# A change to a kernel

A Trainium2 kernel in raw Bass. Each change is traced through the code before it is run; then its result is given, and at the end why.

## The inputs

From the reference program:

~~~python
D_MODEL = 1024
BATCH = 1
SEQ = 128
DEPTH = 2
DEC_BATCH = 1
DEC_SEQ = 128
PAST_LEN = 128
GRID_W = 64
NORM_EPS = 1e-6
MLA_HEADS = 4
MLA_NOPE = 128
MLA_ROPE = 64
MLA_V = 128
Q_LORA = 384
KV_LORA = 256
ROPE_BASE = 10000.0
MLA_SCALE = (MLA_NOPE + MLA_ROPE) ** -0.5
Q_BLOCK = 128
GDN_HEADS = 4
GDN_DK = 64
GDN_DV = 64
GDN_CONV = 3
GDN_CHUNK = 64
RWKV_HEADS = 4
RWKV_N = 64
RWKV_W_LORA = 64
RWKV_A_LORA = 64
RWKV_G_LORA = 128
RWKV_GN_EPS = 64e-5
N_EXPERTS = 64
TOP_K = 8
N_GROUPS = 8
TOPK_GROUPS = 4
D_EXPERT = 256
D_SHARED = 256
ROUTE_SCALE = 2.5
MOE_BLOCK = 128
MLA_W = MLA_HEADS * MLA_V
GDN_QK = GDN_HEADS * GDN_DK
GDN_W = GDN_HEADS * GDN_DV
RWKV_W = RWKV_HEADS * RWKV_N
MIX_W = MLA_W + GDN_W + RWKV_W
GDN_CONV_CH = 2 * GDN_QK + GDN_W
P_MLA = Q_LORA + KV_LORA + MLA_ROPE
P_GDN = GDN_CONV_CH + GDN_W + 4 * GDN_HEADS
P_RWKV = 3 * RWKV_W + 2 * RWKV_W_LORA + 2 * RWKV_A_LORA + RWKV_G_LORA
P_IN = P_MLA + P_GDN + P_RWKV
~~~

The reference program's inputs, by name, type and shape:

~~~text
x_prompt: float32 [1, 128, 1024]
x_sample: float32 [1, 128, 1024]
cache_mla_ckv: float32 [1, 2, 128, 256]
cache_mla_kpe: float32 [1, 2, 128, 64]
state_gdn: float32 [1, 2, 2, 4, 64, 64]
state_rwkv: float32 [1, 2, 2, 4, 64, 64]
c: float32 [1, 1024]
c_ctx: float32 [1024]
ada_w: float32 [2, 1024, 6144]
ada_b: float32 [2, 6144]
norm1: float32 [2, 1024]
w_in: float32 [2, 1024, 2896]
mla_q_norm: float32 [2, 384]
mla_w_uq: float32 [2, 384, 768]
mla_kv_norm: float32 [2, 256]
mla_w_ukv: float32 [2, 256, 1024]
gdn_conv: float32 [2, 3, 768]
gdn_a_log: float32 [2, 2, 4]
gdn_dt_bias: float32 [2, 2, 4]
gdn_norm: float32 [2, 64]
rwkv_mu_prev: float32 [2, 1152]
rwkv_mu_next: float32 [2, 1152]
rwkv_w0: float32 [2, 2, 256]
rwkv_w2: float32 [2, 2, 64, 256]
rwkv_a0: float32 [2, 2, 256]
rwkv_a2: float32 [2, 2, 64, 256]
rwkv_g2: float32 [2, 128, 256]
rwkv_k_k: float32 [2, 256]
rwkv_k_a: float32 [2, 256]
rwkv_r_k: float32 [2, 4, 64]
rwkv_gn_w: float32 [2, 256]
rwkv_gn_b: float32 [2, 256]
w_out: float32 [2, 1024, 1024]
norm2: float32 [2, 1024]
moe_router: float32 [2, 1024, 64]
moe_bias: float32 [2, 64]
moe_w_gu: float32 [2, 64, 1024, 512]
moe_w_down: float32 [2, 64, 256, 1024]
shared_w_gu: float32 [2, 1024, 512]
shared_w_down: float32 [2, 256, 1024]
norm_f: float32 [1024]
~~~

## The kernel

This version passes the check below. Parts that the changes do not touch are left out, as marked.

~~~python
from contextlib import ExitStack
import numpy as np
import concourse.bass as bass
from concourse import mybir
F32 = mybir.dt.float32
I32 = mybir.dt.int32
BF16 = mybir.dt.bfloat16
U32 = mybir.dt.uint32
ALU = mybir.AluOpType
ACT = mybir.ActivationFunctionType
AX = mybir.AxisListType.X
T = 128
# ... lines 13 to 24 left out
P_MLA = QL + KVL + ROPE
Z_G = P_MLA
Z_GATE = Z_G + 3 * HEADS * N
Z_AB = Z_GATE + HEADS * N
Z_R = Z_AB + 4 * HEADS
# ... lines 30 to 41 left out
MORE = TOP_K * 2 * T // CAP
# ... lines 43 to 45 left out
NOWHERE = 2 * T
LEVELS = 6
CONV = 384
SHIFTED = [Z_G + CONV * c for c in range(2)] + [Z_R + CONV * c for c in range(3)]
# ... lines 50 to 56 stand in the diff
    CW += _w
def constants():
# ... lines 59 to 65 stand in the diff
    c["cos"] = np.stack([np.cos(ang)] * 2, 2).reshape(T, ROPE)
    c["sin"] = np.stack([-np.sin(ang), np.sin(ang)], 2).reshape(T, ROPE)
    i, j = np.arange(8)[:, None], np.arange(8)[None, :]
    c["iota"] = np.arange(2 * T + CAP)[None, :] + 0 * p
    c["index"] = 1 + np.arange(EXPERTS)[None, :] + 0 * p
    c["before"] = np.broadcast_to((j < i).reshape(1, 64), (T, 64))
    for k in range(LEVELS):
        L = 1 << k
        m = (p // (2 * L) == f // (2 * L)) & (p // L % 2 == 0) & (f // L % 2 == 1)
        for d, mask in enumerate((m, m.T)):
            c[f"level{k}_{d}"] = np.concatenate([mask[64 * b:64 * b + 64, 64 * b:64 * b + 64] for b in range(2)])
    c["far"] = -BIG * (p == f)
    c["eye"] = p % 64 == np.arange(64)[None, :]
    return np.concatenate([np.asarray(c[n], np.float32).reshape(T, -1) for n in CONSTS], 1)
# ... lines 80 to 94 stand in the diff
    both = [(g, b) for g in range(2) for b in range(2)]
    t = [(("T1", kind, g, b), "A") for g, b in both]
# ... lines 97 to 105 left out
def plan(l):
# ... lines 107 to 110 left out
    for c in range(ZC):
        t += [(("z", c, g), "A") for g in range(2)]
        t += [(("modT",) + turning, "V")] if turning else []
        turning = None
        for la, j, q in chunk_parts(l, c):
# ... lines 116 to 125 stand in the diff
    t += [(("v", b), "V") for b in range(3)] + [(("half", l, 2, 1), "V")]
    t += [(("score", g, h), "A") for g, h in ATTEND[0:2]] + [(("modT", l, 2), "V")]
    for i, (g, h) in enumerate(ATTEND):
# ... lines 129 to 153 left out
class Tiles:
    def __init__(self):
        self.order, self.index, self.who, self.rank, self.start, self.used = [], [], [], [], [], []
        total, used = 0, {"V": 0, "A": 0}
        for l in range(LAYERS):
# ... lines 159 to 163 left out
            self.index.append({n: i for i, (n, _) in enumerate(names)})
            assert len(self.index[l]) == len(names)
# ... lines 166 to 171 left out
    def bank(self, l, name):
        return self.index[l][name] % 8
    def filled(self, l, name):
        return self.start[l] + self.index[l][name] + 1
    def emptied(self, l, name):
        return self.rank[l][name]
def pieces(l):
# ... lines 179 to 184 left out
    return [(w, i % SLOTS) for i, w in enumerate(p)] + [(w, i % 2) for i, w in enumerate(spare)] + \
# ... lines 186 to 188 left out
assert all(p[-12 if ahead_parts(l) else -8][1] == 0 for l, p in enumerate(PIECES))
# ... lines 190 to 194 left out
def parts_used(l, piece):
    la, j, q = piece[1:]
    before = [(a, b) for a in range(LAYERS) for b in range(3) if (a, b) < (la, j)]
    return sum(len(counted(*p)) for p in before) + counted(la, j).index(q) + 1
def index_of(l, what):
    return [w for w, _ in PIECES[l]].index(what)
# ... lines 201 to 208 left out
def ring_pieces(l, s):
    return ring_in_at(l, max(i for i, p in enumerate(PIECES[l]) if p[1] == s))
DOWN_LAYER = [16 * EXPERTS // SLOTS + 16 * PAIRS_MORE * (s < 2) + 16 * (s == 3) for s in range(SLOTS)]
def build(nc, a, consts, outs):
    tiles = Tiles()
    def shared_banks(l):
        early = [tiles.bank(l, ("route", g)) for g in range(2)]
        rest = [n for n in range(8) if n not in early + [tiles.bank(l, ("pos",))]]
        return rest[0:4] + early + rest[4:5]
    y_prompt, y_sample, new_ckv, new_kpe, new_gdn, new_rwkv = outs
    with ExitStack() as ctx:
        def sb(name, n, parts=128):
            return ctx.enter_context(nc.sbuf_tensor(name, [parts, n], F32))
        def sem(name):
            return ctx.enter_context(nc.semaphore(name))
        ring = [sb(f"ring{s}", 4096) for s in range(SLOTS)]
        W1 = sb("W1", 8192)
# ... lines 226 to 228 left out
        HT = sb("hT", KD * 2 * T)
# ... lines 230 to 235 left out
        def cst(name, parts=128):
            o, w = CONSTS[name]
            return C[0:parts, o:o + w]
        def many(ap, *dims):
            p, n = ap.shape
            return ap.rearrange("p (a n) -> p a n", a=1).to_broadcast([p, dims[0], n])
# ... lines 242 to 246 left out
        ident = cst("ident")
# ... lines 248 to 253 left out
        for name, w in [("q_norm", QL), ("kv_norm", KVL), ("gdn_norm", N), ("w0", 512), ("a0", 512), ("k_k", 256),
# ... lines 255 to 258 left out
        small_src = {"q_norm": a["mla_q_norm"], "kv_norm": a["mla_kv_norm"], "gdn_norm": a["gdn_norm"],
                     "w0": a["rwkv_w0"].rearrange("l d c -> l (d c)"), "a0": a["rwkv_a0"].rearrange("l d c -> l (d c)"),
# ... lines 261 to 277 left out
        bias_rows = W1[0:32, 2560:3072]
# ... lines 279 to 283 left out
        egc = sm["egs"][:, 0:16].rearrange("p (d g h) -> p d g h", d=2, g=2)
        egs = sm["egs"][:, 16:32].rearrange("p (d g h) -> p d g h", d=2, g=2)
# ... lines 286 to 292 stand in the diff
                        ("qpe", 512), ("kT", 1536), ("v", 1536)]:
            mla[name] = W1[:, o:o + w]
# ... lines 295 to 299 left out
        prob = [W1[:, 0:256], W1[:, 256:512]]
        pT = [v3(W1[:, 768:1024], 2), v3(W1[:, 1024:1280], 2)]
        rt = v3(W1[:, 7232:7744], 2)
# ... lines 303 to 307 left out
        def work(g, o, n, parts=128):
            if g == 0:
                return W1[0:parts, o:o + n]
# ... lines 311 to 345 left out
        eye = cst("eye")
        down = [v3(W1[:, 2048 * s:2048 * s + 2048], 2) for s in range(SLOTS)]
# ... lines 348 to 375 left out
        xs1 = v3(W1[:, 0:2048], 2)
# ... lines 377 to 385 left out
        filled = sem("tile_filled")
        empty = {"V": sem("tile_emptied_v"), "A": sem("tile_emptied_a")}
# ... lines 388 to 396 left out
        xn_ready = sem("xn_ready")
        mod_ready = sem("modulation_ready")
# ... lines 399 to 405 stand in the diff
        latent_rs = sem("latent_rstd_ready")
        silu_done = sem("z_activated")
# ... lines 408 to 411 left out
        ckv_ready = sem("ckv_ready")
# ... lines 413 to 445 left out
        xT = {"A": sem("xT_ready_a"), "V": sem("xT_ready_v")}
# ... lines 447 to 467 left out
        def _(sp):
# ... lines 469 to 477 left out
            for g, src in enumerate((a["c_ctx"].rearrange("(a n) -> a n", a=1), a["c"])):
                sp.dma_start(c16[:, g, :], src.rearrange("a (p k) -> p (a k)", p=128)).then_inc(c_in, 16)
            for l in range(LAYERS):
                def piece(i, k, n, src):
# ... lines 482 to 485 left out
                    elif held:
                        sp.wait_ge(filled, tiles.filled(l, last_tile(held)))
# ... lines 488 to 494 left out
                for i, (what, _) in enumerate(PIECES[l]):
# ... lines 496 to 524 left out
                def main_pair(p, u, first):
                    for i in range(2):
                        s = 2 * u + i
                        if first:
                            if s < 3:
                                sp.wait_ge(filled, tiles.filled(l, last_tile([w for w, t in PIECES[l] if t == s][-1])))
# ... lines 531 to 588 left out
            for g, dst in enumerate((y_prompt, y_sample)):
# ... lines 590 to 595 left out
        def _(pe):
            def tile(l, name):
                settled[0] = False
                i = tiles.index[l][name]
                assert i == order[0], name
                order[0] += 1
                if i >= 8:
                    need(l, tiles.order[l][i - 8])
                return P[:, i % 8, :]
            def need(l, name):
                pe.wait_ge(empty[tiles.who[l][name]], tiles.emptied(l, name))
# ... lines 607 to 611 left out
            def mm(out, lhsT, rhs, start, stop):
                return pe.matmul(out, lhsT, rhs, start=start, stop=stop)
            order, settled = [0], [False]
            cT = v3(sm["cT"], KD)
            for l in range(LAYERS):
# ... lines 617 to 623 left out
                def ada_part(la, j, q):
                    k_tile = tiles.index[l][("ada", la, j)]
                    if q == 0 and k_tile >= 8:
                        need(l, tiles.order[l][k_tile - 8])
# ... lines 628 to 649 left out
                def turn_ada(la, j):
                    b = tile(l, ("modT", la, j))
                    need(l, ("half", la, j, 1) if halved(la, j) else ("ada", la, j))
                    for k in range(4):
                        last = pe.transpose(b[:, 128 * k:128 * k + 128], stage.rearrange("r (p k) -> r k p", k=4)[:, k, :],
                                            ident)
                    last.then_inc(filled, 1)
                def gate(w, q, h):
                    b = tile(l, ("gate", w, q, h))
                    for k in range(4):
                        last = mm(b[:, 128 * k:128 * k + 128],
                                  modT[:, l, 2 + 3 * w, 4 * h + k, q:q + 1].to_broadcast([128, T]), ident, True, True)
                    last.then_inc(filled, 1)
                if l == 0:
# ... lines 664 to 666 left out
                    for k in range(4):
                        last = pe.transpose(b[:, 32 * k:32 * k + 32], bias_rows.rearrange("r (p k) -> r k p", k=4)[:, k, :],
                                            cst("ident", 32)[:, 0:32])
# ... lines 670 to 674 left out
                def to_columns(which, xn_count):
                    for g in range(2):
                        for n in range(2):
# ... lines 678 to 680 left out
                            for k in range(4):
                                src = (xs1 if which == "h1" else xs)[:, g, 512 * n:512 * n + 512]
# ... lines 683 to 695 stand in the diff
                turning = None
                for c in range(ZC):
                    w = v3(piece(("w_in", c))[:, 0:KD * ZW[c]], KD)
                    for g in range(2):
                        b = tile(l, ("z", c, g))
                        for k in range(KD):
                            last = mm(b[:, 0:ZW[c]], hT[:, k, 128 * g:128 * g + 128], w[:, k, :], k == 0, k == KD - 1)
# ... lines 703 to 706 left out
                    for la, j, q in chunk_parts(l, c):
                        ada_part(la, j, q)
                        if q == 3:
# ... lines 710 to 719 stand in the diff
                    for k in range(3):
                        last = pe.transpose(b[:, 128 * k:128 * k + 128], cqn[:, g, 128 * k:128 * k + 128], ident)
                    last.then_inc(filled, 1)
                for blk in range(3):
                    b = tile(l, ("ckvT", blk))
                    pe.wait_ge(ckv_ready, l * 3 + (blk + 1))
# ... lines 726 to 733 stand in the diff
                    b = tile(l, ("qT", hp))
                    for h in (2 * hp, 2 * hp + 1):
                        for k in range(3):
                            last = mm(b[:, 256 * (h % 2):256 * (h % 2) + 256], uq[:, k, 192 * h:192 * h + 128],
                                      cqT[:, k, :], k == 0, k == 2)
                    last.then_inc(filled, 1)
                for g in range(2):
                    b = tile(l, ("qpe", g))
                    for k in range(3):
                        w = uq[:, k, :].rearrange("p (h n) -> p h n", h=HEADS)[:, :, NOPE:NOPE + ROPE]
                        last = mm(b[:, 0:256], cqT[:, k, 128 * g:128 * g + 128], w, k == 0, k == 2)
                    last.then_inc(filled, 1)
                ada_half(l, 2, 0)
                for g in range(2):
                    b = tile(l, ("qpeT", g))
                    pe.wait_ge(qpe_ready, l * 2 + (g + 1))
                    for h in range(HEADS):
                        last = turn_narrow(b[0:64, 128 * h:128 * h + 128], qpe[:, g, 64 * h:64 * h + 64], ident)
# ... lines 752 to 754 left out
                for h in range(HEADS):
                    b = tile(l, ("kT", h))
                    for k in range(2):
                        last = mm(b[:, 0:384], ukv[:, k, 256 * h:256 * h + 128], ckvT[:, k, :], k == 0, k == 1)
# ... lines 759 to 761 left out
                for d in range(2):
                    gd = gg[:, d, :, :]
                    mm(b[:, 8 * d:8 * d + 8], cst(f"tri{d}"), gd, True, True)
                    last = mm(b[:, 16 + 8 * d:24 + 8 * d], cst(f"strict{1 - d}"), gd, True, True)
                last.then_inc(filled, 1)
                for blk in range(3):
                    b = tile(l, ("v", blk))
                    for k in range(2):
                        w = ukv[:, k, :].rearrange("p (h n) -> p h n", h=HEADS)[:, :, NOPE:NOPE + VDIM]
                        last = mm(b, ckvT[:, k, 128 * blk:128 * blk + 128], w, k == 0, k == 1)
# ... lines 772 to 776 left out
                def score(g, h):
                    b = tile(l, ("score", g, h))
                    keys = slice(128 * g, 128 * (1 + 2 * g))
                    mm(b[:, 0:128 * (1 + g)], qT[:, h, g, :], kT[:, h, keys], True, False)
                    mm(b[:, 0:128 * (1 + g)], qpeT[:, g, h, :], kpeT[:, keys], False, True).then_inc(filled, 1)
# ... lines 782 to 784 left out
                for n, (g, h) in enumerate(ATTEND):
# ... lines 786 to 788 left out
                    for q in range(nk):
                        last = pe.transpose(b[:, 128 * q:128 * q + 128], prob[h % 2][:, 128 * q:128 * q + 128], ident)
# ... lines 791 to 798 left out
                    for q in range(nk):
                        last = mm(b[:, 0:128], pT[h % 2][:, q, :], vv[:, g + q, 128 * h:128 * h + 128],
# ... lines 801 to 804 left out
                def solve(ki):
                    kind = KINDS[ki]
                    def blocks(out, lhsT, rhs):
                        for d in range(2):
                            for h in range(HEADS):
                                c0 = 64 * (4 * d + h)
                                for b in range(2):
                                    rows_b = slice(64 * b, 64 * b + 64)
# ... lines 813 to 909 left out
                for g in range(2):
# ... lines 911 to 916 left out
                    pe.transpose(b[:, 0:128], z[:, g, Z_GD:Z_GD + 128], ident).then_inc(filled, 1)
# ... lines 918 to 925 left out
                for g in range(2):
                    b = tile(l, ("rgate", g))
                    mm(b[:, 0:256], gdT[g], g2, True, True).then_inc(filled, 1)
# ... lines 929 to 1091 left out
                mm(bk[:, 128:192], cst("ones"), chosen[:, 1, :], False, True).then_inc(filled, 1)
# ... lines 1093 to 1233 left out
        def _(act):
            def row(ap, l):
                return ap[l:l + 1, :].partition_broadcast(128)
            def f(l, name):
                act.wait_ge(filled, tiles.filled(l, name))
                return P[:, tiles.bank(l, name), :]
            def done(ins, name):
                assert tiles.rank[now[0]][name] == cnt[0] + 1 and tiles.who[now[0]][name] == "A", name
                cnt[0] += 1
                ins.then_inc(empty["A"], 1)
# ... lines 1244 to 1246 left out
            for g, src in enumerate((a["x_prompt"], a["x_sample"])):
                act.dma_start(x[:, g, :], src[0]).then_inc(x_in, 16)
            act.dma_start(bias_rows[0:24, :], a["ada_b"].rearrange("l (m n) -> (l m) n", n=512)).then_inc(adab_in, 16)
            for w, name in enumerate(("norm1", "norm2")):
# ... lines 1251 to 1253 left out
            act.activation(sm["rs"][:, 0:1], sm["cT"][:, 4:5], ACT.Silu)
            act.wait_ge(c_in, 32)
            act.activation(v3(sm["cT"], KD)[:, :, 0:2], c16.rearrange("p g k -> p k g"), ACT.Silu
# ... lines 1257 to 1259 left out
            for l in range(LAYERS):
# ... lines 1261 to 1263 left out
                def stage_ada(la, j):
                    name = ("half", la, j, 0) if halved(la, j) else ("ada", la, j)
                    done(act.activation(stage, f(l, name), ACT.Copy), name)
                def norm(which, n):
                    for g in range(2):
                        if which:
                            act.wait_ge(empty["V"], tiles.emptied(l, ("out", 1, g)))
                        ins = act.activation(W1[:, 6144:7168] if which == 0 else PR[:, 0:D], x[:, g, :], ACT.Square,
# ... lines 1272 to 1292 left out
                conv = a["gdn_conv"]
                for j, (tap, mu) in enumerate(((0, "rwkv_mu_prev"), (2, "rwkv_mu_next"))):
                    act.dma_start(mix3[:, j, 0:768], conv[l:l + 1, tap, :].partition_broadcast(128)
                                  ).then_inc(mix_in, 16)
                    act.dma_start(mix3[:, j, 768:1920], row(a[mu], l)).then_inc(mix_in, 16)
                act.dma_start(mix3[:, 2, 0:768], conv[l:l + 1, 1, :].partition_broadcast(128)
                              ).then_inc(mix_in, 16)
                def latent_squares():
# ... lines 1301 to 1305 left out
                    for g in range(2):
                        act.activation(cqn[:, g, :], z[:, g, 0:QL], ACT.Square, accum_out=sm["ss"][:, 4 * g:4 * g + 1])
                        act.drain()
                        act.activation(ckvn[:, 2 * g, :], z[:, g, QL:QL + KVL], ACT.Square,
# ... lines 1310 to 1320 stand in the diff
                        act.activation(z[:, g, Z_GATE:Z_GATE + 256], z[:, g, Z_GATE:Z_GATE + 256], ACT.Silu)
                    act.activation(beta, z[:, :, Z_AB + 8:Z_AB + 16].rearrange("p g (d h) -> p d g h", d=2), ACT.Sigmoid)
# ... lines 1323 to 1336 left out
                for c in range(ZC):
                    for g in range(2):
                        name = ("z", c, g)
                        done(act.activation(z[:, g, 512 * c:512 * c + ZW[c]], f(l, name)[:, 0:ZW[c]], ACT.Copy), name)
# ... lines 1341 to 1345 left out
                    if c == 2:
                        act.wait_ge(latent_eps, l + 1)
# ... lines 1348 to 1359 stand in the diff
                for blk in range(3):
                    name = ("ckvT", blk)
# ... lines 1362 to 1374 stand in the diff
                    act.activation(z[:, g, Z_GD:Z_GD + 128], z[:, g, Z_GD:Z_GD + 128], ACT.Sigmoid)
                act.drain()
                act.nop().then_inc(lora_z, 1)
                stage_ada(l, 2)
                for g in range(2):
                    name = ("qpeT", g)
                    done(act.activation(qpeT[:, g, :, :].rearrange("p h t -> p (h t)"), f(l, name)[0:64, :],
                                        ACT.Copy), name)
                for h in range(HEADS):
                    name = ("kT", h)
                    done(act.activation(kT[:, h, :], f(l, name)[:, 0:384], ACT.Copy), name)
                act.wait_ge(filled, tiles.filled(l, ("v", 2)))
# ... lines 1387 to 1405 left out
                for n in range(8):
# ... lines 1407 to 1411 left out
                    done(act.activation(dst, v3(f(l, name), 4), ACT.Copy), name)
                    if n == 3 and ahead_parts(l):
                        stage_ada(l + 1, 0)
                def ainv(ki):
                    kind = KINDS[ki]
                    def take(dst, name):
                        done(act.activation(dst.rearrange("p d h n -> p (d h n)"), f(l, name)[dst_rows(name), :], ACT.Copy),
                             name)
                    def dst_rows(name):
                        return slice(64 * name[-1], 64 * name[-1] + 64)
# ... lines 1422 to 1432 left out
                    for g in range(2):
                        name = ("V", kind, g, 0)
                        done(act.activation(VV[g][64:128, :, :], v3(f(l, name)[64:128, 0:256], HEADS), ACT.Copy), name)
                act.wait_ge(filled, tiles.filled(l, ("mla", 1, 3)))
# ... lines 1437 to 1442 left out
                for g in range(2):
                    for s in range(2):
                        name = ("qkT", g, s)
                        done(act.activation(qkT[g][:, s, :, :].rearrange("p h t -> p (h t)"), f(l, name)[0:64, :],
                                            ACT.Copy), name)
                act.wait_ge(gates_v, l * 4 + 4)
                act.wait_ge(empty["V"], tiles.emptied(l, ("decay",)))
# ... lines 1450 to 1460 left out
                for g in range(2):
                    name = ("wdT", g)
                    done(act.activation(nat[g]["wdT"][0:64, :], f(l, name)[0:64, :], ACT.Copy), name)
                    name = ("gdT", g)
                    done(act.activation(gdT[g], f(l, name)[:, 0:128], ACT.Copy), name)
# ... lines 1466 to 1469 left out
                for g in range(2):
                    name = ("rgate", g)
                    done(act.activation(nat[g]["gate"], f(l, name)[:, 0:256], ACT.Copy), name)
# ... lines 1473 to 1503 left out
                for g in range(2):
                    for s in ("KTt", "RT", "BT", "KhT"):
# ... lines 1506 to 1508 left out
                        done(act.activation(dst, b, ACT.Copy), name)
# ... lines 1510 to 1539 left out
                for g in range(2):
                    for n in range(2):
                        name = ("rows", g, n)
                        cols = slice(512 * n, 512 * n + 512)
                        act.activation(rows[:, g, cols], f(l, name), ACT.Copy)
                        done(act.activation(rows_hi[:, g, cols], f(l, name), ACT.Copy), name)
                assert cnt[0] == max(r for n, r in tiles.rank[l].items() if tiles.who[l][n] == "A")
                sh_banks = shared_banks(l)
                gub, tb = sh_banks[4:6], sh_banks[6]
                for g in range(2):
                    act.wait_ge(sh_full, l * 2 + (g + 1))
                    act.activation(sg[g], P[:, gub[g], 0:FF], ACT.Silu).then_inc(sh_silu, 1)
# ... lines 1552 to 1557 left out
                def x_half(i, n):
                    act.wait_ge(xT_full, n + 1)
                    act.activation(xe[i][:, 0:4, :], v3(P[:, xy[0], :], 4), ACT.Copy).then_inc(xT["A"], 1)
                def silu(i, n):
                    act.wait_ge(g_full, n + 1)
                    act.activation(sg[i], P[:, gb, 0:FF], ACT.Silu).then_inc(silu_e, 1)
                def turned(i, n):
                    act.wait_ge(t_full, n + 1)
                    act.activation(ohT[i], v3(P[:, tb, 256:512], 2), ACT.Copy)
                    act.activation(aeT[i], v3(P[:, tb, 0:256], 2), ACT.Copy).then_inc(t_ready, 1)
                def weights(i, n):
                    act.wait_ge(w_full, n + 1)
                    act.activation(slot_w[:, i:i + 1], P[:, gb, 0:1], ACT.Copy).then_inc(w_ready, 1)
                def y_parts(n):
                    act.wait_ge(y_full, n + 1)
                    for h in range(2):
                        act.activation(y_hi[:, h, :], P[:, xy[h], :], ACT.Copy).then_inc(hi_ready, 1)
                    for h in range(2):
                        act.wait_ge(rest_ready, 2 * n + (h + 1))
                        act.activation(y_mid[:, h, :], y_rest[:, h, :], ACT.Copy).then_inc(mid_ready, 1)
# ... lines 1578 to 1629 left out
        def _(dve):
            def f(l, name):
                dve.wait_ge(filled, tiles.filled(l, name))
                return P[:, tiles.bank(l, name), :]
            def done(ins, name):
                assert tiles.rank[now[0]][name] == cnt[0] + 1 and tiles.who[now[0]][name] == "V", name
                cnt[0] += 1
                ins.then_inc(empty["V"], 1)
            def tt(out, p, q, op):
                return dve.tensor_tensor(out, p, q, op)
# ... lines 1640 to 1650 left out
            for l in range(LAYERS):
# ... lines 1652 to 1668 left out
                def second_half(la, j):
                    name = ("half", la, j, 1)
                    dve.wait_ge(empty["A"], tiles.emptied(l, ("half", la, j, 0)))
# ... lines 1672 to 1699 left out
                c0 = mix3[:, 2, 768:1920]
                tt(c0, mix3[:, 0, 768:1920], mix3[:, 1, 768:1920], ALU.add)
# ... lines 1702 to 1714 stand in the diff
                                      ALU.mult, ALU.add)
# ... lines 1716 to 1724 stand in the diff
                    dve.scalar_tensor_tensor(out=cqn[:, g, :], in0=z[:, g, 0:QL], scalar=sm["rs"][:, 2 * g:2 * g + 1],
                                             in1=small["q_norm"], op0=ALU.mult, op1=ALU.mult).then_inc(cq_ready, 1)
                for blk, g in ((0, 0), (1, None), (2, 1)):
                    if g is None:
                        dve.wait_ge(ctx_in, l * 32 + 32)
                        dve.nop().then_inc(ckv_ready, 1)
                        continue
                    kp = z[:, g, QL + KVL:P_MLA]
                    if g == 0:
                        dve.tensor_copy(kpe[:, 0, :], kp)
                    else:
                        q4 = kp.rearrange("p (a s n) -> p a s n", a=2, s=2)
                        r4 = rt[:, 0, 0:64].rearrange("p (a s n) -> p a s n", a=2, s=2)
                        s4 = cst("sin").rearrange("p (a s n) -> p a s n", a=2, s=2)
                        for s in range(2):
                            tt(r4[:, :, s, :], q4[:, :, 1 - s, :], s4[:, :, s, :], ALU.mult)
                        tt(kpe[:, 2, :], kp, cst("cos"), ALU.mult)
                        dve.drain()
                        tt(kpe[:, 2, :], kpe[:, 2, :], rt[:, 0, 0:64], ALU.add)
# ... lines 1744 to 1749 stand in the diff
                dve.drain()
                dve.scalar_tensor_tensor(out=sm["t16"], in0=sm["gg"], scalar=-1.0, in1=sm["gg"], op0=ALU.mult,
                                         op1=ALU.min).then_inc(gates_v, 1)
                dve.wait_ge(silu_done, l + 1)
                for g in range(2):
                    qk = z[:, g, Z_G:Z_G + 512]
# ... lines 1756 to 1773 left out
                for g in range(2):
                    qk = v3(z[:, g, Z_G:Z_G + 512], 8)
# ... lines 1776 to 1787 stand in the diff
                    if g == 0:
                        ins = dve.tensor_copy(qpe[:, 0, :], b[:, 0:256])
# ... lines 1790 to 1792 left out
                    else:
# ... lines 1794 to 1797 left out
                        s4 = cst("sin").rearrange("p (x a s n) -> p x a s n", x=1, a=2, s=2)
                        for h in range(HEADS):
                            for s in range(2):
                                tt(dst[:, 2 * h:2 * h + 2, s, :], src[:, 2 * h:2 * h + 2, 1 - s, :],
                                   cst("sin").rearrange("p (a s n) -> p a s n", a=2, s=2)[:, :, s, :], ALU.mult)
                        tt(v3(qpe[:, 1, :], 4), v3(rt[:, 1, 0:256], 4), many(cst("cos"), 4), ALU.mult)
# ... lines 1804 to 1809 stand in the diff
                for blk in range(3):
                    name = ("v", blk)
# ... lines 1812 to 1822 left out
                for n, (g, h) in enumerate(ATTEND):
# ... lines 1824 to 1836 left out
                def solve(ki):
# ... lines 1838 to 1840 left out
                    for g in range(2):
                        dve.wait_ge(lm_ready, 2 * LEVELS * (2 * l + ki) + (g + 1))
                        tt(v3(TT[g].rearrange("p d h n -> p (d h n)"), 8), many(eye, 8),
# ... lines 1844 to 1846 left out
                    for k in range(1, LEVELS):
                        for g in range(2):
                            for b in range(2):
                                name = ("X", kind, g, k, b)
                                rows_b = slice(64 * b, 64 * b + 64)
                                done(tt(v3(XX[g][rows_b, :, :, :].rearrange("p d h n -> p (d h n)"), 8),
                                        many(eye[rows_b, :], 8), v3(f(l, name)[rows_b, :], 8), ALU.subtract), name)
# ... lines 1854 to 1862 left out
                    for g in range(2):
                        U = R[kind][g]
                        for d in range(2):
                            name = ("W", kind, g, d)
                            rows_d = slice(64 * (1 - d), 64 * (1 - d) + 64)
# ... lines 1868 to 1874 left out
                dve.wait_ge(filled, tiles.filled(l, ("mla", 1, 3)))
                for g in range(2):
                    dve.wait_ge(empty["A"], tiles.emptied(l, ("row", g, 1)))
# ... lines 1878 to 1890 left out
                vg = [v3(z[:, g, Z_G + 512:Z_G + 768], HEADS) for g in range(2)]
# ... lines 1892 to 1894 left out
                kg = v3(z[:, 0, Z_G + 256:Z_G + 512], HEADS)
# ... lines 1896 to 1916 left out
                for g in range(2):
# ... lines 1918 to 1920 left out
                    done(tt(nat[g]["a"], f(l, name), small["a0"], ALU.add), name)
# ... lines 1922 to 1932 left out
                for g in range(2):
                    dve.wait_ge(rw_a, l * 4 + (g + 1))
                    dve.tensor_scalar(nat[g]["lw"], nat[g]["lw"], -float(np.exp(-0.5)), None, ALU.mult).then_inc(rwp, 1)
                    ka = many(small["k_a"], 2)
                    dve.scalar_tensor_tensor(out=kd[g], in0=aa[g], scalar=-1.0, in1=ka, op0=ALU.add, op1=ALU.mult)
                    dve.drain()
                    tt(kd[g], kd[g], many(k_[g], 2), ALU.mult)
                    dve.drain()
                    tt(kd[g], kd[g], many(k_[g], 2), ALU.add)
# ... lines 1942 to 1996 left out
                for g in range(2):
                    if g:
                        name = ("S0T", g)
                        b = f(l, name)
                        dve.wait_ge(empty["A"], tiles.emptied(l, ("cc", g)))
# ... lines 2002 to 2055 left out
                for n in range(2):
                    for g in range(2):
                        name = ("out", n, g)
                        cols = slice(512 * n, 512 * n + 512)
# ... lines 2060 to 2064 left out
                for g in range(2):
                    scores = sm["scores"][:, 64 * g:64 * g + 64]
                    dve.wait_ge(empty["A"], tiles.emptied(l, ("route", g)))
# ... lines 2068 to 2115 left out
                assert cnt[0] == max(r for n, r in tiles.rank[l].items() if tiles.who[l][n] == "V")
# ... lines 2117 to 2121 left out
                sums, xy, gb = sh_banks[0:4], sh_banks[4:6], tiles.bank(l, ("pos",))
# ... lines 2123 to 2126 left out
                def select(i, e):
                    ramp = cst("iota")[:, 0:CAP].rearrange("p (a b c) -> p a b c", a=1, b=1).to_broadcast([128, 2, 2, CAP])
# ... lines 2129 to 2167 left out
                def more_pair(j):
# ... lines 2169 to 2171 left out
                    for s in range(2):
                        e = dve.value_load(most[0:1, bass.ds(2 * j + (1 + s), 1)], min_val=0, max_val=EXPERTS - 1)
                        at = dve.value_load(most[0:1, bass.ds(2 * j + (1 + MORE + s), 1)], min_val=0, max_val=NOWHERE)
                        half = slice(CAP * s, CAP * s + CAP)
                        ramp = many(cst("iota")[:, bass.ds(at, CAP)], 2)
# ... lines 2177 to 2205 left out
                for g in range(2):
                    for h in range(2):
                        cols = slice(512 * h, 512 * h + 512)
                        tt(xs[:, g, cols], P[:, sums[2 * g + h], :], gateB[:, 1, g, cols], ALU.mult)
# ... lines 2210 to 2219 left out
        def _(pool):
# ... lines 2221 to 2223 left out
            pool.wait_ge(ident_in, 16)
# ... lines 2225 to 2234 stand in the diff
                            if k == 0:
                                pool.wait_ge(at_ready, l * 4 + (2 * ki + g + 1))
                            elif k == 2:
                                pool.wait_ge(tt_ready, l * 4 + (2 * ki + g + 1))
                            elif k > 2:
                                pool.wait_ge(filled, tiles.filled(l, ("X", kind, g, k - 2, 1)))
                            o, w = CONSTS[f"level{k}_0"]
                            for b in range(2):
                                rows_b = slice(64 * b, 64 * b + 64)
# ... lines 2244 to 2247 left out
                for g in range(2):
                    pool.wait_ge(empty["A"], tiles.emptied(l, ("rows", g, 1)))
# ... lines 2250 to 2280 left out
                for c in (1, 2, 3):
# ... lines 2282 to 2286 left out
                    for half in range(2):
                        js = slice(MORE // 2 * half, MORE // 2 * half + MORE // 2)
                        hit = v3(row["hit"], MORE // 2)
                        pool.tensor_tensor(hit, many(row["slot"], MORE // 2),
                                           wide(cst("iota", 1)[:, 1 + js.start:1 + js.stop], EXPERTS), ALU.subtract)
# ... lines 2292 to 2294 left out
                        pool.tensor_tensor(hit, hit, many(cst("index", 1), MORE // 2), ALU.mult)
# ... lines 2296 to 2325 left out
_OUTS = [(1, T, D), (1, T, D), (1, LAYERS, T, KVL), (1, LAYERS, T, ROPE), (1, LAYERS, 2, HEADS, N, N),
         (1, LAYERS, 2, HEADS, N, N)]
def kernel(**inputs):
# ... lines 2329 to 2339 left out
    outs = [nc.dram_tensor(f"out_{i}", s, F32, kind="ExternalOutput").ap() for i, s in enumerate(_OUTS)]
# ... lines 2341 to 2343 left out
~~~

## The check

Each version is built for the chip and then run in the instruction-level simulator with its race detector on. The run must end, and the outputs must be finite and agree with the reference within bounds. A version can fail by a data race, a semaphore race, a deadlock, NaN or inf, wrong values, a read of memory that it has not written, or a refusal by the build. The simulator fills memory that was never written with NaN and refuses most reads of bytes that still belong to an earlier tile.

## Change 1, to the kernel above

~~~diff
--- before.py
+++ after.py
@@ -50,7 +50,7 @@
 CONSTS = {}
 CW = 0
 for _n, _w in [("ident", 128), ("ones", 128), ("tri0", 128), ("tri1", 128), ("strict0", 128), ("strict1", 128),
-               ("cen0", 128), ("cen1", 128), ("prev", 128), ("next", 128), ("half0", 1), ("half1", 1),
+               ("cen0", 128), ("cen1", 128), ("half0", 1), ("half1", 1),
                ("cos", 64), ("sin", 64), ("before", 64), ("iota", 2 * T + CAP), ("index", 64)] + \
               [(f"level{k}_{d}", 64) for k in range(LEVELS) for d in range(2)] + [("eye", 64), ("far", 128)]:
     CONSTS[_n] = (CW, _w)
@@ -59,7 +59,7 @@
     p, f = np.arange(T)[:, None], np.arange(T)[None, :]
     c = {"ident": p == f, "ones": np.ones((T, T)), "tri0": p <= f, "tri1": p >= f, "strict0": p < f,
          "strict1": p > f, "cen0": (p <= f) * 1.0 - (p < T // 2), "cen1": (p >= f) * 1.0 - (p >= T // 2),
-         "prev": p == f - 1, "next": p == f + 1, "half0": p < T // 2, "half1": p >= T // 2}
+         "half0": p < T // 2, "half1": p >= T // 2}
     half = ROPE // 2
     inv = ROPE_BASE ** (-np.arange(0, half, 2) / half)
     ang = np.stack([(p // GRID_W) * inv[None], (p % GRID_W) * inv[None]], 1)
@@ -80,15 +80,16 @@
 GATES = [(w, q, n) for w in range(2) for q in range(2) for n in range(2)]
 ATTEND = [(g, h) for g in range(2) for h in range(HEADS)]
 KINDS = ["gdn", "rwkv"]
-CONVS = [(g, c) for c in range(5) for g in range(2)]
+CHUNKS = 5
+SHIFT_READY = [("z", 2, 1), ("z", 2, 1), ("z", 4, 1), ("z", 4, 1), ("z", 5, 1)]
+def shift_landed(l, c):
+    return 64 * (l * len(range(c % 2, CHUNKS, 2)) + c // 2 + 1)
 def chunk_parts(l, c):
     return [(l, 1, q) for q in {1: [0], 2: [1], 3: [2, 3]}.get(c, [])]
 def halved(la, j):
     return j == 2 or (j == 0 and la > 0)
 def counted(la, j):
     return [0, 2] if halved(la, j) else [0, 1, 2]
-def chunk_convs(c):
-    return CONVS[0:4] if c == 3 else []
 def ahead_parts(l):
     return [(l + 1, 0, q) for q in range(4)] if l + 1 < LAYERS else []
 def solve_tiles(kind):
@@ -116,10 +117,7 @@
             if q == 3:
                 t += [(("ada", la, j), "A")]
                 turning = (la, j)
-        t += [(("conv",) + q, "A") for q in chunk_convs(c)]
-    t += [(("conv",) + q, "A") for q in CONVS[4:8]]
     t += [(("cqT", g), "A") for g in range(2)] + [(("ckvT", b), "A") for b in range(3)]
-    t += [(("conv",) + q, "A") for q in CONVS[8:10]]
     t += [(("qT", k), "A") for k in range(2)] + [(("qpe", g), "V") for g in range(2)] + [(("half", l, 2, 0), "A")]
     t += [(("qpeT", g), "A") for g in range(2)]
     t += [(("kT", h), "A") for h in range(HEADS)] + [(("decay",), "V")]
@@ -286,7 +284,7 @@
         comb = sm["comb"].rearrange("p (g e) -> p g e", g=2)
         mix3 = v3(PR[:, 0:5760], 3)
         conv_sq = [PR[:, 5760:6272], PR[:, 6272:6784]]
-        conv_t = [[W1[:, o:o + CONV], W1[:, o + CONV:o + 2 * CONV]] for o in range(4160, 7232, 2 * CONV)]
+        shifted = [W1[:, o:o + 4 * CONV].rearrange("p (s g n) -> p s g n", s=2, g=2) for o in (4160, 4160 + 4 * CONV)]
         o = 0
         mla = {}
         for name, w in [("cqn", 768), ("ckvn", 768), ("kpe", 192), ("cqT", 768), ("ckvT", 768), ("kpeT", 384),
@@ -399,7 +397,8 @@
         mod_col = sem("first_modulation_ready")
         ada_used = sem("modulation_weights_used")
         z_mid = sem("z_scaled")
-        conv_in = sem("neighbours_scaled")
+        shift_in = [sem(f"shifted_rows_in{s}") for s in range(2)]
+        conv_done = sem("neighbours_added")
         lora_z = sem("lora_inputs_ready")
         latent_sq = sem("latent_squares_ready")
         latent_eps = sem("latent_mean_square_ready")
@@ -683,13 +682,6 @@
                                 last = pe.transpose(b[:, 128 * k:128 * k + 128],
                                                     src.rearrange("r (p k) -> r k p", k=4)[:, k, :], ident)
                             last.then_inc(filled, 1)
-                def convolve(g, c):
-                    n = CONVS.index((g, c))
-                    b = tile(l, ("conv", g, c))[:, 0:CONV]
-                    pe.wait_ge(z_mid, l * 10 + n + 1)
-                    mm(b, cst("prev"), conv_t[n % 4][0], True, False)
-                    mm(b, cst("next"), conv_t[n % 4][1], False, False)
-                    mm(b, ident, z[:, g, SHIFTED[c]:SHIFTED[c] + CONV], False, True).then_inc(filled, 1)
                 to_columns("h1", 1)
                 need(l, ("h1", 0, 1))
                 need(l, ("h1", 1, 1))
@@ -710,10 +702,6 @@
                             turning = (la, j)
                     if l == 0 and c == 2:
                         pe.wait_ge(const_in, 16)
-                    for q in chunk_convs(c):
-                        convolve(*q)
-                for q in CONVS[4:8]:
-                    convolve(*q)
                 for g in range(2):
                     b = tile(l, ("cqT", g))
                     pe.wait_ge(cq_ready, l * 2 + (g + 1))
@@ -726,8 +714,6 @@
                     for k in range(2):
                         pe.transpose(b[:, 128 * k:128 * k + 128], ckvn[:, blk, 128 * k:128 * k + 128], ident)
                     turn_narrow(b[0:64, 256:384], kpe[:, blk, :], ident).then_inc(filled, 1)
-                for q in CONVS[8:10]:
-                    convolve(*q)
                 uq = v3(piece("uq")[:, 0:3 * 768], 3)
                 need(l, ("cqT", 1))
                 for hp in range(2):
@@ -1310,11 +1296,10 @@
                                        accum_out=sm["ss"][:, 4 * g + 1:4 * g + 2])
                         act.drain()
                     act.nop().then_inc(latent_sq, 1)
-                def convolved(g, c):
-                    name = ("conv", g, c)
-                    done(act.activation(z[:, g, SHIFTED[c]:SHIFTED[c] + CONV], f(l, name)[:, 0:CONV],
-                                        ACT.Silu if c < 2 else ACT.Copy), name)
                 def gates():
+                    act.wait_ge(conv_done, l * CHUNKS + 2)
+                    for g in range(2):
+                        act.activation(z[:, g, Z_G:Z_G + 768], z[:, g, Z_G:Z_G + 768], ACT.Silu)
                     act.drain()
                     act.nop().then_inc(silu_done, 1)
                     for g in range(2):
@@ -1348,12 +1333,8 @@
                         act.activation(sm["rs"][:, 0:4], sm["st8"][:, 0:4], ACT.Ln)
                         act.drain()
                         act.activation(sm["rs"][:, 0:4], sm["rs"][:, 0:4], ACT.Exp, scale=-0.5).then_inc(latent_rs, 1)
-                    for q in chunk_convs(c):
-                        convolved(*q)
                     if c == 3:
                         gates()
-                for q in CONVS[4:8]:
-                    convolved(*q)
                 for g in range(2):
                     name = ("cqT", g)
                     done(act.activation(cqT[:, :, 128 * g:128 * g + 128], v3(f(l, name)[:, 0:384], 3), ACT.Copy), name)
@@ -1362,13 +1343,11 @@
                     b = f(l, name)
                     act.activation(ckvT[:, :, 128 * blk:128 * blk + 128], v3(b[:, 0:256], 2), ACT.Copy)
                     done(act.activation(kpeT[:, 128 * blk:128 * blk + 128], b[0:64, 256:384], ACT.Copy), name)
-                for q in CONVS[8:10]:
-                    convolved(*q)
                 for hp in range(2):
                     name = ("qT", hp)
                     done(act.activation(qT[:, 2 * hp:2 * hp + 2, :, :].rearrange("p h g t -> p (h g t)"), f(l, name),
                                         ACT.Copy), name)
-                act.drain()
+                act.wait_ge(conv_done, l * CHUNKS + 5)
                 for g in range(2):
                     act.activation(z[:, g, Z_WD:Z_WD + 128], z[:, g, Z_WD:Z_WD + 128], ACT.Tanh)
                 for g in range(2):
@@ -1702,13 +1681,17 @@
                 dve.drain()
                 dve.tensor_scalar(c0, c0, -1.0, 1.0, ALU.mult, ALU.add).then_inc(mix_c, 1)
                 dve.drain()
-                def neighbours(n):
-                    g, c = CONVS[n]
-                    zc = z[:, g, SHIFTED[c]:SHIFTED[c] + CONV]
-                    if n >= 4:
-                        dve.wait_ge(filled, tiles.filled(l, ("conv",) + CONVS[n - 4]))
-                    tt(conv_t[n % 4][0], zc, mix3[:, 0, CONV * c:CONV * c + CONV], ALU.mult)
-                    tt(conv_t[n % 4][1], zc, mix3[:, 1, CONV * c:CONV * c + CONV], ALU.mult).then_inc(conv_in, 1)
+                def neighbours(c):
+                    s, cols = c % 2, slice(CONV * c, CONV * c + CONV)
+                    zc = z[:, :, SHIFTED[c]:SHIFTED[c] + CONV]
+                    dve.wait_ge(shift_in[s], shift_landed(l, c))
+                    for k in range(2):
+                        tt(shifted[s][:, k, :, :], shifted[s][:, k, :, :], many(mix3[:, k, cols], 2), ALU.mult)
+                    dve.drain()
+                    dve.wait_ge(z_mid, l * CHUNKS + c + 1)
+                    tt(zc, zc, shifted[s][:, 0, :, :], ALU.add)
+                    dve.drain()
+                    tt(zc, zc, shifted[s][:, 1, :, :], ALU.add).then_inc(conv_done, 1)
                 dve.wait_ge(latent_sq, l + 1)
                 for g in range(2):
                     dve.tensor_scalar(sm["st8"][:, 2 * g:2 * g + 1], sm["ss"][:, 4 * g:4 * g + 1], 1.0 / QL, EPS,
@@ -1716,9 +1699,6 @@
                     last = dve.tensor_scalar(sm["st8"][:, 2 * g + 1:2 * g + 2], sm["ss"][:, 4 * g + 1:4 * g + 2], 1.0 / KVL,
                                              EPS, ALU.mult, ALU.add)
                 last.then_inc(latent_eps, 1)
-                dve.wait_ge(empty["A"], tiles.emptied(l, ("z", 2, 1)))
-                for n in range(4):
-                    neighbours(n)
                 dve.wait_ge(small_in, l * (16 * 13) + 16 * 13)
                 dve.wait_ge(latent_rs, l + 1)
                 for g in range(2):
@@ -1744,6 +1724,8 @@
                     dve.scalar_tensor_tensor(out=ckvn[:, blk, :], in0=z[:, g, QL:QL + KVL],
                                              scalar=sm["rs"][:, 2 * g + 1:2 * g + 2], in1=small["kv_norm"],
                                              op0=ALU.mult, op1=ALU.mult).then_inc(ckv_ready, 1)
+                for c in range(2):
+                    neighbours(c)
                 dve.wait_ge(empty["A"], tiles.emptied(l, ("z", 3, 1)))
                 dtb = small["dt"].rearrange("p (d a h) -> p d a h", d=2, a=1).to_broadcast([128, 2, 2, 4])
                 tt(gg, z[:, :, Z_AB:Z_AB + 8].rearrange("p g (d h) -> p d g h", d=2), dtb, ALU.add)
@@ -1776,12 +1758,8 @@
                     tt(qk, qk, wide(sm["nqk"][:, 8 * g:8 * g + 8], 64), ALU.mult).then_inc(fin_v, 1)
                 dve.nop().then_inc(gates_v, 1)
                 take_ada(l, 1)
-                dve.wait_ge(empty["A"], tiles.emptied(l, ("z", 4, 1)))
-                for n in range(4, 8):
-                    neighbours(n)
-                dve.wait_ge(empty["A"], tiles.emptied(l, ("z", 5, 1)))
-                for n in range(8, 10):
-                    neighbours(n)
+                for c in range(2, 4):
+                    neighbours(c)
                 for g in range(2):
                     name = ("qpe", g)
                     b = f(l, name)
@@ -1804,6 +1782,7 @@
                         dve.drain()
                         tt(qpe[:, 1, :], qpe[:, 1, :], rt[:, 0, 0:256], ALU.add).then_inc(qpe_ready, 1)
                         done(dve.nop(), name)
+                neighbours(4)
                 name = ("decay",)
                 dve.tensor_scalar(sm["ngc"], f(l, name)[:, 0:16], -1.0, None, ALU.mult)
                 done(dve.tensor_copy(sm["gcs"], f(l, name)[:, 0:32]), name)
@@ -2225,10 +2204,29 @@
             pool.tensor_copy(identb, ident).then_inc(identb_ready, 1)
             for l in range(LAYERS):
                 pool.wait_ge(mix_c, l + 1)
-                for n, (g, c) in enumerate(CONVS):
-                    pool.wait_ge(conv_in, l * 10 + n + 1)
-                    zc = z[:, g, SHIFTED[c]:SHIFTED[c] + CONV]
-                    pool.tensor_tensor(zc, zc, mix3[:, 2, CONV * c:CONV * c + CONV], ALU.mult).then_inc(z_mid, 1)
+                pool.drain()
+                for s in range(2):
+                    pool.memset(shifted[s][0:32, 0, :, :], 0.0)
+                    pool.memset(shifted[s][96:128, 1, :, :], 0.0)
+                pool.drain()
+                def shift(c):
+                    s = c % 2
+                    zc = z[:, :, SHIFTED[c]:SHIFTED[c] + CONV]
+                    pool.wait_ge(empty["A"], tiles.emptied(l, SHIFT_READY[c]))
+                    if c >= 2:
+                        pool.wait_ge(conv_done, l * CHUNKS + c - 1)
+                    for a0, a1 in ((0, 112), (112, T - 1)):
+                        pool.dma_start(shifted[s][a0 + 1:a1 + 1, 0, :, :], zc[a0:a1]).then_inc(shift_in[s], 16)
+                        pool.dma_start(shifted[s][a0:a1, 1, :, :], zc[a0 + 1:a1 + 1]).then_inc(shift_in[s], 16)
+                def centre(c):
+                    zc = z[:, :, SHIFTED[c]:SHIFTED[c] + CONV]
+                    pool.wait_ge(shift_in[c % 2], shift_landed(l, c))
+                    pool.tensor_tensor(zc, zc, many(mix3[:, 2, CONV * c:CONV * c + CONV], 2), ALU.mult).then_inc(z_mid, 1)
+                for some in ((0, 1), (2, 3), (4,)):
+                    for c in some:
+                        shift(c)
+                    for c in some:
+                        centre(c)
                 for ki, kind in enumerate(KINDS):
                     for k in range(LEVELS):
                         for g in range(2):
~~~

### Trace

1. Hunks in order.
   - `CONSTS` and `constants()` lose `prev` and `next`.
   - `CONVS` and `chunk_convs` give way to `CHUNKS`, `SHIFT_READY`, `shift_landed`.
   - `plan` loses the `conv` tiles, so most bank numbers after z chunk 3 move.
   - `conv_t` becomes `shifted`, two views in `W1`.
   - `conv_in` goes; `shift_in[0..1]` and `conv_done` arrive.
   - PE loses `convolve` and its calls.
   - ACT loses `convolved`; `gates()` gains a wait and a Silu; a drain becomes a wait on `conv_done`.
   - DVE `neighbours` is rewritten and its calls move.
   - Pool gains memsets, SBUF-to-SBUF DMAs and a whole-chunk centre product.

2. Shapes and placement. `W1[:, o:o + 4 * CONV]` is 1536 columns, so n=384. The views are 4160:5696 and 5696:7232, the span the old `range(4160, 7232, 2 * CONV)` covered. The `mla` list adds up as 768+768+192+768+768+384 = 3648, then `qpe` 3648:4160, `kT` 4160:5696, `v` 5696:7232. So `shifted[0]` is exactly `kT` and `shifted[1]` exactly `v`; `rt` starts at 7232, clear of both. The lifetimes against `kT` and `v` need checking (step 8).

3. Readiness of z. `P_MLA`=704, so chunks 0 and 1 are columns 704:1472, inside z chunks 0..2. `Z_R` = 704+768+256+16 = 1744, so chunks 2 and 3 are 1744:2512, inside z chunk 4 (2048:2560). Chunk 4 is 2512:2896, ending in z chunk 5. `SHIFT_READY` names z 2, 2, 4, 4, 5 with g=1, the last evacuation of each, and ACT's increments rise in its program order. The sources are complete.

4. Row movement. Are rows off by one, or left unwritten? Side 0 sends `zc[0:112]` to rows 1:113 and `zc[112:127]` to 113:128, so row t holds z[t-1]. Side 1 sends `zc[1:113]` to 0:112 and `zc[113:128]` to 112:127, so row t holds z[t+1]. Row 0 of side 0 and row 127 of side 1 come from the memsets of 0:32 and 96:128, which start on quadrants. These match the old masks `p == f - 1` and `p == f + 1`. After the in-place product those rows are 0 times a finite mix, still 0, so reuse by c=2, 3, 4 keeps the border. Each memset overlaps rows a DMA overwrites; `pool.drain()` stands between, and the Trainium skill says a drain waits for the engine to go fully idle. No NaN source remains.

5. Semaphore counts. Each shift issues four DMAs of 16, so 64. For s=0 the chunks are 0, 2, 4, three per layer: layer 0 waits 64, 128, 192; layer 1 starts at 64*(3+1)=256. For s=1 there are two per layer: 64, 128, then 192, 256. Four DMAs share one semaphore, and the skill page on DMA warns that another transfer's partial increments can fill a count. Can shift(2) add to `shift_in[0]` before both waiters of 64 have passed? Pool's own centre(0) wait precedes shift(2) on its queue. DVE's wait precedes `conv_done` 1, and shift(2) waits `l * CHUNKS + 2 - 1` = 1. Shift(3) waits 2, shift(4) waits 3, which is neighbours(2), the last reader of `shifted[0]`. In layer 1 shift(0) follows `mix_c` 2, which DVE emits after neighbours(4) of layer 0. The full 64 is then the only way to meet each wait.

6. Races on z. DMA reads `zc`; Pool's centre product writes it after `shift_landed`, so after all four reads. DVE adds to it after `z_mid` at `l * CHUNKS + c + 1`, and centres run in order 0..4. The two adds have a drain between; so do the products and the first add. The two products touch disjoint k. The next user of chunks 0 and 1 is ACT's Silu after `conv_done` l*5+2, then DVE after `silu_done`, which follows an ACT drain. Chunks 2 and 3 had only `ACT.Copy` before, so no activation is lost. ACT's Tanh and Sigmoid on columns 2512 up wait `conv_done` 5. The old drain there guarded ACT's own write to those columns; the writer is now DVE, and the semaphore covers it.

7. Operands. `many(mix3[:, k, cols], 2)` is [128,2,384], equal to `shifted[s][:, k, :, :]` and `zc`. Mix columns 384c match the 768+1152 layout. Pool touches only SBUF. The DMAs are plain copies with partitions in dim 0. Pool is ordered after the mix rows by `mix_c`, as before.

8. Does `kT` overwrite `shifted[0]` early? ACT waits `conv_done` 5 before the LoRA activations, and the `kT` copies come later on that queue; neighbours(4) is the last user. `v` is written by DVE after neighbours(4), whose drains come after neighbours(3) on the same queue, and the DMAs into `shifted[1]` were awaited in neighbours(3). Both close. `mix3` was last read by centre(4) and neighbours(4), and ACT's and DVE's later work follows `conv_done` 5.

9. Deadlock at `gates()`. ACT stalls at c=3 for `conv_done` 2. DVE reaches neighbours(0) after `latent_rs`, which ACT gave at c=2, and after `small_in` and `ctx_in`. Pool's shifts 0 and 1 need only z 2. The DVE wait for z(3,1) and the `silu_done` wait come after neighbours(1). No cycle.

10. Deadlock later. DVE `take_ada(l, 1)` needs the modT tile, staged by ACT after gates(), with ACT free. Neighbours(2) and (3) need z 4; Pool issues shifts 2, 3 and centres 2, 3 with `conv_done` 1 and 2 already up. DVE's `qpe` needs PE tiles eight after cqT or earlier; going back from `qpe` 1 are qpe0, which DVE empties before neighbours(4), and qT1, qT0, ckvT2..0, cqT1, cqT0, all evacuated before ACT's wait for 5. `qT` 0 reuses modT's bank, emptied by DVE before neighbours(2). Neighbours(4) needs z 5, evacuated before cqT. PE's `half` and `qpeT` fall after `qpe` in the order and neither gates neighbours(4). The wait for 5 is met.

11. The early memsets. They run after `mix_c` l+1 only, earlier than the old `conv_t` writes, and 5696:7232 covers ACT's Square scratch `W1[:, 6144:7168]` of norm 0. Is that ordered? The mix DMAs are issued by ACT after the `norm` definition, and DVE emits `mix_c` in a stretch whose beginning (1672 to 1699) and norm's call are left out. DVE presumably takes the norm statistics there, which would order both Squares, but the printed lines do not show it. The `down` use of the layer before ends before x is complete, which the norm needs. This is the one place not closed in print.

12. Leftover names. `conv_t`, `conv_in`, `convolve`, `CONVS` have no use in the printed lines, and a surviving `("conv", ...)` lookup would raise a KeyError while tracing. Semaphores grow by two net; the total is not printed.

13. Weighing. Rows, counts, columns, lifetimes and wait order all close. The riskiest access is Pool's early memset of `shifted[1]` over the norm scratch, held by `pool.wait_ge(mix_c, l + 1)`, whose feeding lines are partly unseen; a data race there is the leading alternative. The forecast is a pass.

Verdict before the run: it passes the check (chance of passing: 80 in 100).

### Result

The version failed with a semaphore race.

~~~text
SemaphoreRace: PE (I-1103) waits for semaphore $142 ckv_ready >= 1, which can be met by DVE (I-9550) (incremented it to 1) and also by DVE (I-9550) (incremented it to 1), DVE (I-9552) (incremented it to 2), DVE (I-9558) (incremented it to 3): on hardware the wait may pass after either.
~~~

## Trying a fix

The message concerns `ckv_ready`. PE's I-1103 waits for at least 1, the count for `("ckvT", 0)` in layer 0. DVE's I-9550 is the block 0 `scalar_tensor_tensor`; I-9552 is the `dve.nop()` of block 1; I-9558 is the block 2 product. The `nop` is sequencer-only: it follows the `ctx_in` wait, which does not order it behind the block 0 product, so nothing puts its increment after I-9550's. It could supply the 1 while `ckvn[:, 0, :]` is being written. Before the change, PE ran `convolve` for `CONVS[4:8]` first. Its `z_mid` waits followed DVE's later `neighbours(4)` to `neighbours(7)`, so all three increments preceded I-1103. Deleting that loop removed this order. A repair can order I-9552 after I-9550. A drain before the `nop` does so at the producer, for both layers; block 2 already drains. The printed `qpe_ready` path keeps its order.

~~~diff
--- before.py
+++ after.py
@@ -1708,4 +1708,5 @@
                     if g is None:
                         dve.wait_ge(ctx_in, l * 32 + 32)
+                        dve.drain()
                         dve.nop().then_inc(ckv_ready, 1)
                         continue
~~~

With the drain, the block 1 increment follows the block 0 product's completion, and block 2 follows both, so counts 1, 2 and 3 each have one meaning. No count, space or wait cycle changes. The remaining risk is a second fault behind this one: another wait that leaned on the removed `convolve` order in left-out lines, or Pool's early memset over the norm scratch. The printed lines otherwise close, so a pass is more likely than not. Chance of passing: 75 in 100.

The patched version passed the check.

The pass confirms that a drain before the block 1 `nop` closes the race; the patched version was not run on a chip. It is a cure, because the `nop` can no longer count ahead of the unfinished block 0 product. The tries match I-9550, I-9552 and I-9558 to lines by code order, since no printed listing numbers the instructions.

## Why change 1 failed

The deciding rule is on the Trainium skill's PSUM page: a nop runs on the sequencer, which waits only for earlier instructions to be dispatched, so its increment is no sign that they completed. The unpatched lines also stand in the passing kernel, where PE's `z_mid` waits in `convolve` protected them. A chip could be harmed too: PE could transpose an unfinished `ckvn` block. No chip run shows it.

The trace in hindsight. No step checked `pe.wait_ge(ckv_ready, l * 3 + (blk + 1))` against its incrementers. Step 1 listed "PE loses `convolve` and its calls", but nobody listed the waits that left with it; step 5 counted only `shift_in` and `conv_done`. Step 13's "wait order all close" was false: it assumed that unchanged semaphores keep their ordering.

The printed code showed otherwise. After the change PE reaches `ckvT` behind `cq_ready`, which DVE gives before the ckv loop, and a tile eight back, `ada` by the plan's order, which ACT empties before `gates()`. Step 10 was wrong to place that staging after `gates()`: `done` asserts the rank order, and the old ACT took the `conv` tiles, ranked after `ada`, ahead of `gates()`. Were it after, ACT's wait for `conv_done` 2 would have put the whole ckv loop ahead of PE's wait. By contrast with the bare `nop` of the ckv loop, `act.nop().then_inc(latent_sq, 1)` has a drain before it.

Step 11's open question about the early memsets of `shifted` was no fault under the check: the patched version keeps them. Step 3 was wrong to put columns 1744:2512 inside z chunk 4: they begin in z chunk 3, which ACT evacuates before z chunk 4, so the wait on `("z", 4, 1)` still covers them.

To carry over. When a change deletes blocks that wait on another engine, list what those waits ordered by transitivity, then recheck later semaphores on the same engines. Look above all for a nop's increment that follows an engine instruction's increment of the same semaphore with no drain, and no wait that orders the two, between.
